# A change to a kernel

A Trainium2 kernel in raw Bass. Each change is traced through the code before it is run; then its result is given, and at the end why.

## The inputs

From the reference program:

~~~python
D_MODEL = 1024
BATCH = 1
SEQ = 1024
DEPTH = 2
GRID_W = 64
N_META = 16
EPS = 1e-6
ATTN_HEADS = 8
ATTN_KV_HEADS = 2
HEAD_DIM = 128
KV_REP = ATTN_HEADS // ATTN_KV_HEADS
ROPE_AXIS_DIM = HEAD_DIM // 2
ROPE_THETA = 10000.0
Q_BLOCK = 128
ATTN_WIDTH = ATTN_HEADS * HEAD_DIM
KV_WIDTH = ATTN_KV_HEADS * HEAD_DIM
S5_WIDTH = D_MODEL
S5_GROUP = 16
S5_GROUPS = S5_WIDTH // S5_GROUP
S5_STATE = 64
EVEN_IN_WIDTH = 2 * ATTN_WIDTH + 2 * KV_WIDTH + 2 * S5_WIDTH
EVEN_SPLITS = (ATTN_WIDTH, ATTN_WIDTH + KV_WIDTH, ATTN_WIDTH + 2 * KV_WIDTH,
               2 * ATTN_WIDTH + 2 * KV_WIDTH, 2 * ATTN_WIDTH + 2 * KV_WIDTH + S5_WIDTH)
MLSTM_WIDTH = 2 * D_MODEL
MLSTM_HEADS = 8
MLSTM_HEAD_V = MLSTM_WIDTH // MLSTM_HEADS
MLSTM_HEAD_QK = MLSTM_HEAD_V // 2
CONV_W = 5
CHUNK = 64
PAD_FRONT = CHUNK - N_META
NEG_BIG = -1e9
N_EVEN = (DEPTH + 1) // 2
N_ODD = DEPTH // 2
kernel_name = 'hybrid_attn_s5_mlstm_encoder'
~~~

The reference program's inputs, by name, type and shape:

~~~text
x: float32 [1, 1024, 1024]
meta_tokens: float32 [16, 1024]
norm_pre: float32 [2, 1024]
norm_post: float32 [2, 1024]
w_in_even: float32 [1, 1024, 4608]
q_norm: float32 [1, 128]
k_norm: float32 [1, 128]
ssm_a_re: float32 [1, 2, 64, 64]
ssm_a_im: float32 [1, 2, 64, 64]
ssm_log_dt: float32 [1, 2, 64]
ssm_b_re: float32 [1, 2, 64, 64, 16]
ssm_b_im: float32 [1, 2, 64, 64, 16]
ssm_c_re: float32 [1, 2, 64, 16, 64]
ssm_c_im: float32 [1, 2, 64, 16, 64]
ssm_d: float32 [1, 1024]
w_glu: float32 [1, 1024, 1024]
b_glu: float32 [1, 1024]
w_out_even: float32 [1, 2048, 1024]
w_in_odd: float32 [1, 1024, 4096]
conv_w: float32 [1, 5, 2048]
conv_b: float32 [1, 2048]
w_q: float32 [1, 8, 256, 128]
w_k: float32 [1, 8, 256, 128]
w_v: float32 [1, 8, 256, 256]
w_igate: float32 [1, 2, 2048, 8]
b_igate: float32 [1, 2, 8]
w_fgate: float32 [1, 2, 2048, 8]
b_fgate: float32 [1, 2, 8]
w_ogate: float32 [1, 2048, 2048]
b_ogate: float32 [1, 2048]
head_norm: float32 [1, 2048]
mlstm_skip: float32 [1, 2048]
w_out_odd: float32 [1, 2048, 1024]
~~~

## The kernel

This version passes the check below. Parts that the changes do not touch are left out, as marked.

~~~python
from contextlib import ExitStack, contextmanager
import math
import numpy as np
import concourse.bass as bass
from concourse import mybir
D = 1024
L = 1040
META = 16
P = 128
KC = D // P
HEADS, KV, HD = 8, 2, 128
G, GP, NS = 64, 16, 64
T = P // GP
CH = L // T
GB = 8
W2 = 2048
MH, MV, MK = 8, 256, 128
# ... lines 18 to 27 left out
PIECES = [(0, 264), (264, 512), (776, 264)]
# ... lines 29 to 41 left out
class Signal:
    def __init__(self, sem, per=1, credit=0):
        self.sem, self.per, self.credit = sem, per, credit
    def start(self, eng):
        eng.sem_inc(self.sem, self.credit)
    def wait(self, eng, i, k):
        eng.wait_ge(self.sem, i * self.per + (k + self.credit))
class Steps:
    def __init__(self, eng, sem):
        self.eng, self.sem, self.n, self.base = eng, sem, 0, 0
    def __call__(self, instruction):
        instruction.then_inc(self.sem, 1)
        self.n += 1
        self.eng.wait_ge(self.sem, self.base + self.n)
# ... lines 56 to 61 left out
    def loop(self, count, per):
        before = self.n
        with self.eng.Fori(0, count) as i:
            self.n, self.base = 0, i * per + before
            yield i
            assert self.n == per, (self.n, per)
        self.n, self.base = before + count * per, 0
def trunk(nc, a, out):
    outer = ExitStack()
    Stage.finished = []
    with outer:
# ... lines 73 to 76 left out
        d = dict(
# ... lines 78 to 82 left out
            tab=dram("tab", G // GB, P, 2, 2, GB // 2 * T * GP),
# ... lines 84 to 90 left out
        given = dict(w=room[:, 0:2 * D].rearrange("p (b n) -> p b n", b=2),
                     x=[room[:, 2 * D + q * 2 * FIRST_COLS:2 * D + (q + 1) * 2 * FIRST_COLS].rearrange(
                         "p (k m) -> p k m", k=2) for q in range(4)],
                     w_loaded=[low.sem(f"w_loaded{b}") for b in range(2)],
                     x_loaded=[low.sem(f"x_loaded{b}") for b in range(4)],
                     raw=room[:, 0:2 * KC * P].rearrange("p (b k n) -> p b k n", b=2, k=KC))
# ... lines 97 to 101 left out
        with ExitStack() as even:
# ... lines 103 to 106 left out
            gates_stored = [se.sem(f"gates_stored{b}") for b in range(2)]
# ... lines 108 to 120 left out
                t["Z"] = Stage(nc, with_z).sb("Z", [P, CH + 1, 2, G])
# ... lines 122 to 126 left out
            given["ready"] = [[], [(glu_stored[b].sem, glu_stored[b].credit + 16 * (KC // 2)) for b in range(2)]]
        with ExitStack() as with_h:
            sh = Stage(nc, with_h)
            h = [sh.sb(n, [P, KC, L], F32R) for n in ("h_hi", "h_lo")]
            units, count = odd_units()
# ... lines 132 to 146 left out
            given["ready"] = [[(hh_stored[b], 16 * count) for b in range(2)] for count in (KC // 2, KC)]
# ... lines 148 to 150 left out
class Stage:
    count = 0
# ... lines 153 to 155 left out
    def sb(self, name, shape, dtype=F32):
        Stage.count += 1
        return self.stack.enter_context(self.nc.sbuf_tensor(f"{name}_{Stage.count}", shape, dtype))
    def ps(self, name, columns):
        Stage.count += 1
        return self.stack.enter_context(self.nc.psum_tensor(f"{name}_{Stage.count}", [P, columns], F32))
    def sem(self, name):
        Stage.count += 1
        self.sems.append(self.nc.alloc_semaphore(f"{name}_{Stage.count}"))
        return self.sems[-1]
    def flag(self, name, per=1, credit=0):
        return Signal(self.sem(name), per, credit)
# ... lines 168 to 181 left out
def constants(nc, top, a, c):
    NA = sum(n for _, n in COLS_A)
    c["ident"] = top.sb("ident", [P, P])
# ... lines 185 to 188 left out
    with stage(nc) as s:
        ra, rb = s.sb("ra", [P, P]), s.sb("rb", [P, P])
        pt = s.ps("pt", 512)
        loaded, turned = s.sem("params_loaded"), s.sem("turned")
        with nc.Block() as block:
            @block.sync
            def _(sp):
                sp.dma_start(c["ident"][:, :], a["ident"]).then_inc(loaded, 16)
                at = 0
                for name, n in COLS_A:
                    c[name] = at
                    sp.dma_start(ra[at:at + n, :], a[name].rearrange("(r p) -> r p", p=P)).then_inc(loaded, 16)
                    at += n
                sp.dma_start(rb[0:CONV * 16, :], a["conv_w"].rearrange("w (r p) -> (w r) p", p=P)).then_inc(loaded, 16)
            @block.vector
            def _(dve):
                nc.vector.memset(c["ones"][:, :], 1.0)
                nc.vector.memset(c["eps"][:, :], EPS)
                dve.wait_ge(turned, 1)
# ... lines 208 to 212 left out
            def _(pe):
                pe.wait_ge(loaded, 16 * (len(COLS_A) + 2))
                nc.tensor.transpose(pt[:, 0:NA], ra[0:NA, :], c["ident"][0:NA, 0:NA])
                nc.tensor.transpose(pt[:, 128:128 + CONV * 16], rb[0:CONV * 16, :],
                                    c["ident"][0:CONV * 16, 0:CONV * 16]).then_inc(turned, 1)
    a_cols = c["cols_a"]
    c["col"] = lambda name, i: a_cols[:, c[name] + i:c[name] + i + 1]
class Weights:
    def __init__(self, nc, s, units, raw, loaded, tiles=None):
# ... lines 222 to 224 left out
        self.raw, self.loaded = raw, loaded
        self.hi, self.lo = s.sb("w_hi", [P, 2, KC, P], F32R), s.sb("w_lo", [P, 2, KC, P], F32R)
        self.split = s.flag("w_split", per=2 * units, credit=4)
        self.used = s.flag("w_used", per=units, credit=2)
        self.steps = s.sem("split_steps")
    def load(self, sp, i, u, source):
        self.split.wait(sp, i, 2 * (u - 1))
        half = self.tiles[u] // 2
        for part in range(2):
            tiles = slice(part * half, (part + 1) * half)
            sp.dma_start(self.raw[:, u % 2, tiles, :], source[:, tiles, :]).then_inc(self.loaded[u % 2][part], 16)
    def split_all(self, gp, turns, ones):
        self.split.start(gp)
        do = Steps(gp, self.steps)
        with do.loop(turns, 2 * self.units) as i:
            for u in range(self.units):
                b, half = u % 2, self.tiles[u] // 2
                for part in range(2):
                    gp.wait_ge(self.loaded[b][part], i * (8 * self.units) + 16 * (u // 2 + 1))
                    if part == 0:
                        self.used.wait(gp, i, u - 1)
                    tiles = slice(part * half, (part + 1) * half)
                    hi, lo, raw = self.hi[:, b, tiles], self.lo[:, b, tiles], self.raw[:, b, tiles]
                    one = ones[:, 0:1].unsqueeze(2).broadcast_to([P, half, P])
                    do(self.nc.gpsimd.tensor_tensor(hi, raw, one, ALU.mult))
                    self.nc.gpsimd.tensor_tensor(lo, raw, hi.bitcast(F32), ALU.subtract).then_inc(self.split.sem, 1)
    def product(self, pe, i, u, region, x, first=True, last=True, between=None):
        b, kc = u % 2, self.tiles[u]
        for k in range(kc):
            if k % (kc // 2) == 0:
                self.split.wait(pe, i, 2 * u + 1 + k // (kc // 2))
            hi, lo = x(k)
            for w, z in ((self.hi, lo), (self.hi, hi), (self.lo, hi)):
                for off, n in PIECES:
                    ins = self.nc.tensor.matmul(region[:, PO + off:PO + off + n], w[:, b, k, :], z[:, off:off + n],
                                                start=(first and k == 0 and w is self.hi and z is lo),
                                                stop=(last and k == kc - 1 and w is self.lo))
            if between is not None and k < kc - 1:
                between(k)
        ins.then_inc(self.used.sem, 1)
        return ins
def pair(x):
    return lambda k: (x[0][:, k, :], x[1][:, k, :])
ROWS = []
# ... lines 269 to 275 stand in the diff
        sp.dma_start(dst[0:META - off, :], a["meta_tokens"][off:META, :]).then_inc(sem, 16)
        sp.dma_start(dst[META - off:m, :], a["x"][0:off + m - META, :]).then_inc(sem, 16)
        return 32
    sp.dma_start(dst[0:m, :], a["x"][off - META:off - META + m, :]).then_inc(sem, 16)
    return 16
def project_rows(nc, a, d, c, w_out, cat, layer, tiles, given, stored, out=None, h=None, then=None, then_sums=None):
    HK, SL, HQ = KC, 3, 2
    NQ = HK // HQ
    NTL = len(tiles)
    groups = [tiles[g:g + SL] for g in range(0, NTL, SL)]
    NG = len(groups)
    W = max(sum(m for _, m in g) for g in groups)
    more = h is not None
    NORMS = 2 if more else 1
    with stage(nc) as s:
        x = h if more else [s.sb(n, [P, HK, L], F32R) for n in ("x_hi", "x_lo")]
        w = [s.sb(n, [P, HK, D], F32R) for n in ("w_hi", "w_lo")]
        wr = given["w"]
        xr = given["x"] + [s.sb("x_raw", [P, HQ, W]) for q in range(len(given["x"]), NQ)]
        part = early = s.sb("part", [P, 2, D])
        resid, y = s.sb("resid", [P, 2, D]), s.sb("y", [P, 2, D])
        sq = wr[:, 0, :]
        gain = s.sb("gain", [P, NORMS, D])
        stat = s.sb("stat", [P, NTL, NORMS, 3])
        if then:
            slot = [then_sums[:, b * 1024:(b + 1) * 1024] for b in range(2)] + [s.ps("slot2", 1024)]
        else:
            slot = [s.ps(f"slot{b}", 1024) for b in range(SL)]
        turn = s.ps("turn", 1024)
        wl = given["w_loaded"]
        wh_done, wl_done, w_used = s.sem("w_hi_done"), s.sem("w_lo_done"), s.sem("w_used")
        xl = given["x_loaded"]
        xh_done, xl_done = s.sem("x_hi_done"), s.sem("x_lo_done")
        summed = s.sem("tile_summed")
# ... lines 310 to 314 left out
        scaled, turned = s.sem("rows_scaled"), s.sem("rows_turned")
# ... lines 316 to 323 left out
        with nc.Block() as block:
            @block.sync
            def _(sp):
# ... lines 327 to 333 left out
                def load_w(at):
                    if at >= 2:
                        sp.wait_ge(wl_done, 2 * (at - 1))
                    sp.dma_start(wr[:, at % 2, :], wv[at]).then_inc(wl[at % 2], 16)
                for sem, count in given["ready"][0]:
                    sp.wait_ge(sem, count)
# ... lines 340 to 352 left out
                for j in range(NORMS):
                    name, at = (("norm_post", layer), ("norm_pre", layer + 1))[j]
                    sp.dma_start(gain[:, j, :], a[name][at * D:(at + 1) * D].unsqueeze(0).broadcast_to([P, D])
                                 ).then_inc(gain_loaded, 16)
                for sem, count in given["ready"][1]:
                    sp.wait_ge(sem, count)
# ... lines 359 to 370 left out
                def fetch(t):
                    off, m = tiles[t]
                    b = t % 2
                    if not more and t == 0:
                        for sem, count in given["res_ready"]:
                            sp.wait_ge(sem, count)
                    sp.wait_ge(part_stored[b], 16 * len(range(b, NTL, 2)))
                    if t >= 2:
# ... lines 379 to 382 left out
                        sp.wait_ge(stored[b], 16 * (t // 2))
# ... lines 384 to 390 left out
                for t, (off, m) in enumerate(tiles):
                    sp.wait_ge(made, t + 1)
                    dst = d["res"][off:off + m, :] if more else out[off - META:off - META + m, :]
                    sp.dma_start(dst, resid[0:m, t % 2, :]).then_inc(stored[t % 2], 16)
                    if t + 2 < NTL:
                        fetch(t + 2)
                if not more:
                    sp.wait_ge(stored[0], 16 * ((NTL + 1) // 2))
                    sp.wait_ge(stored[1], 16 * (NTL // 2))
            @block.gpsimd
            def _(gp):
                for at in range(2 * HK):
                    if at == HK // 2:
                        for sem, count in given["ready"][1]:
                            gp.wait_ge(sem, count)
                    gp.wait_ge(wh_done, at + 1)
                    for n in range(2):
                        cols = slice(n * 512, n * 512 + 512)
                        nc.gpsimd.tensor_tensor(w[1][:, at % HK, cols], wr[:, at % 2, cols],
                                                w[0][:, at % HK, cols].bitcast(F32), ALU.subtract).then_inc(wl_done, 1)
# ... lines 411 to 415 left out
            def _(pe):
# ... lines 417 to 430 left out
                def turn_rows(t):
# ... lines 432 to 435 left out
                    for k in range(KC):
# ... lines 437 to 439 left out
                        if k % 4 == 3:
                            ins.then_inc(turned, 1)
# ... lines 442 to 452 left out
                for hf in range(2):
                    for k in range(1 - hf, HK):
                        pe.wait_ge(xl_done, hf * NG * HK + k + 1)
                        pe.wait_ge(wl_done, 2 * (hf * HK + k + 1))
                        for t in range(SL):
# ... lines 458 to 460 left out
                            if k == HK - 1:
                                ins.then_inc(summed, 1)
                    for t in range(SL, NTL):
# ... lines 464 to 469 left out
                        ins.then_inc(summed, 1)
# ... lines 471 to 481 left out
            def _(act):
                def w_hi(hf, k):
                    at = hf * HK + k
                    act.wait_ge(wl[at % 2], 16 * (at // 2 + 1))
                    if hf:
                        if k < HK - 1:
                            act.wait_ge(w_used, k + 1)
                        else:
                            act.wait_ge(summed, NTL)
                    nc.scalar.activation(w[0][:, k, :], wr[:, at % 2, :], ACT.Copy).then_inc(wh_done, 1)
                def x_hi(hf, g, ks=range(HK)):
                    off, n = group_cols(g)
                    for k in ks:
                        if k % HQ == 0:
                            act.wait_ge(xl[k // HQ], 16 * (hf * NG + g + 1))
                            if hf and k == 0:
                                act.wait_ge(summed, min((g + 1) * SL, NTL))
                        nc.scalar.activation(x[0][:, k, off:off + n], xr[k // HQ][:, k % HQ, 0:n], ACT.Copy).then_inc(xh_done, 1)
                def part_copy(t):
                    m = tiles[t][1]
                    act.wait_ge(summed, t + 1)
                    if t >= 2:
                        act.wait_ge(part_stored[t % 2], 16 * (t // 2))
                    for n in range(2):
                        cols = slice(n * 512, n * 512 + 512)
                        nc.scalar.activation(part[0:m, t % 2, cols], slot[t % SL][0:m, cols],
                                             ACT.Copy).then_inc(part_copied, 1)
# ... lines 509 to 517 left out
                def split_h(t):
                    off, m = tiles[t]
                    for n in range(2):
                        act.wait_ge(turned, 2 * t + n + 1)
                        nc.scalar.activation(h[0][:, 4 * n:4 * n + 4, off:off + m],
                                             turn[:, 512 * n:512 * n + 4 * m].rearrange("p (k t) -> p k t", k=4),
                                             ACT.Copy).then_inc(hi_done, 1)
# ... lines 525 to 555 left out
            def _(dve):
                v = nc.vector
                do = Steps(dve, steps)
                for hf in range(2):
                    for g in range(NG):
                        off, n = group_cols(g)
                        for k in range(HK):
                            dve.wait_ge(xh_done, (hf * NG + g) * HK + k + 1)
                            v.tensor_tensor(x[1][:, k, off:off + n], xr[k // HQ][:, k % HQ, 0:n],
                                            x[0][:, k, off:off + n].bitcast(F32), ALU.subtract).then_inc(xl_done, 1)
# ... lines 566 to 570 left out
                def make(t):
                    off, m = tiles[t]
                    b = t % 2
                    dve.wait_ge(summed, NTL + t + 1)
                    dve.wait_ge(tile_loaded[b], loads_until(t))
                    if more and t >= 2:
                        dve.wait_ge(turned, 2 * t - 2)
                    for n in range(2):
                        cols = slice(n * 512, n * 512 + 512)
                        v.tensor_tensor(y[0:m, b, cols], slot[(NTL + t) % SL][0:m, cols], early[0:m, b, cols],
                                        ALU.add).then_inc(added, 1)
# ... lines 582 to 584 left out
                    v.tensor_tensor(resid[0:m, b, :], y[0:m, b, :], resid[0:m, b, :], ALU.add).then_inc(made, 1)
# ... lines 586 to 589 left out
                def lower(t):
                    off, m = tiles[t]
                    for n in range(2):
                        dve.wait_ge(hi_done, 2 * t + n + 1)
                        v.tensor_tensor(h[1][:, 4 * n:4 * n + 4, off:off + m],
                                        turn[:, 512 * n:512 * n + 4 * m].rearrange("p (k t) -> p k t", k=4),
                                        h[0][:, 4 * n:4 * n + 4, off:off + m].bitcast(F32),
                                        ALU.subtract).then_inc(lo_done, 1)
# ... lines 598 to 602 left out
def s5_tensors(s, room):
    t = {}
    t["B"] = room[:, 0:2 * G * GP].rearrange("p (q g n) -> p q g n", q=2, g=G)
    at = 2 * G * GP
    for name in ("pw_in", "pw_out"):
# ... lines 608 to 615 left out
LN2_HI, LN2_LO = 0.693359375, -2.12194440e-4
PI2_A, PI2_B = 6.28125, 0.0019350051879882812
PI2_C = 2 * math.pi - PI2_A - PI2_B
GIVEN_LOADS = 16 * (6 + T)
def load_given(eng, a, given):
    loaded = given["loaded"]
    for r in range(2):
        rows = slice(r * NS, (r + 1) * NS)
        for q, part in enumerate(("re", "im")):
            eng.dma_start(given["a"][:, q, rows], a["ssm_a_" + part][r]).then_inc(loaded, 16)
        eng.dma_start(given["log_dt"][rows, :],
                      a["ssm_log_dt"][r:r + 1, :].broadcast_to([NS, G])).then_inc(loaded, 16)
    for j in range(T):
        eng.dma_start(given["d"][:, j, :], a["ssm_d"].rearrange("(g p) -> g p", p=GP)).then_inc(loaded, 16)
def load_matrices(eng, a, given):
    for r in range(2):
        rows = slice(r * NS, (r + 1) * NS)
        for q, part in enumerate(("re", "im")):
            eng.dma_start(given["b"][rows, q, :, :],
                          a["ssm_b_" + part][r].rearrange("g n p -> n g p")).then_inc(given["b_loaded"], 16)
            eng.dma_start(given["c"][:, q, :, rows],
                          a["ssm_c_" + part][r].rearrange("(k g) q n -> (g q) k n", k=KC)).then_inc(given["c_loaded"], 16)
def complex_table(eng, do, out, tmp, pw, x, sign, groups=GB):
    v, tt = eng, eng.tensor_tensor
    def p(q):
        return pw[:, q].rearrange("p s g -> p g s").unsqueeze(3).broadcast_to([P, groups, T, GP])
    def y(q):
        return x[:, q].unsqueeze(2).broadcast_to([P, groups, T, GP])
    do.free(tt(tmp[:, 0], p(0), y(0), ALU.mult))
    do(tt(tmp[:, 1], p(1), y(1), ALU.mult))
    do(tt(out[:, 0], tmp[:, 0], tmp[:, 1], ALU.subtract))
    do.free(tt(tmp[:, 0], p(0), y(1 if sign > 0 else 2), ALU.mult))
# ... lines 648 to 750 stand in the diff
    with do.loop(CH // 2, 6) as i:
        for b in range(2):
            now = t["Z"][:, bass.ds(i * 2 + b, 1), :, :]
            nxt = t["Z"][:, bass.ds(i * 2 + (b + 1), 1), :, :].rearrange("p k q g -> p (k q) g")
            gp.sem_inc(turns, 1)
            do(tt(tmp[:, :, :, :], now.broadcast_to([P, 2, 2, G]),
                  t["step"][:, :, :].rearrange("p (o q) g -> p o q g", o=2), ALU.mult))
            do(tt(nxt, nxt, tmp[:, :, 0, :], ALU.add))
            gp.sem_inc(turns, 1)
            do(tt(nxt, nxt, tmp[:, :, 1, :], ALU.add))
TABLE_STEPS = 4 + 2 * 6
def s5_outputs(nc, a, c, d, t, vt, given, heads_stored):
    BACK = (T - 1) * GP
    K = 2 * BACK + GP
    HALF = GB // 2
    NB = G // GB
    with stage(nc) as s:
        us = s.sb("us", [P, 2, GB, CH])
        apart = s.sb("b_apart", [P, 2, 2, GB, 32 + GP])
        diag = s.sb("diag", [GP, G, GP])
        table = s.sb("tab", [P, 4, 2, GB, T, GP])
        kt = s.sb("kt", [32 + GP, GB, K])
        toe = s.sb("toe", [P, 2, GB, P])
        rhs = s.sb("rhs", [P, 2, GB, 2, CH])
        ys = vt[:, :, :, :].rearrange("p t n f -> p (t n f)")[:, 0:2 * GB * CH].rearrange("p (b g c) -> p b g c", b=2, g=GB)
        ends = [s.ps(f"lags{b}", 512) for b in range(2)]
        zero = [s.ps(f"lag_zero{b}", 512) for b in range(2)]
        yp = [s.ps(f"yp{b}", 512) for b in range(4)]
        u_loaded = [s.sem(f"u_loaded{b}") for b in range(2)]
        tab_loaded, set_apart = [s.sem(f"table_loaded{b}") for b in range(4)], s.sem("b_set_apart")
        first_half = s.sem("first_half_loaded")
# ... lines 782 to 787 left out
        uv = d["u"].rearrange("s p g c -> (s p) g c")
        yv = d["y"].rearrange("g p s c -> s p g c")
        ydone = d["y"].rearrange("(j g) p s c -> j (g p) (s c)", j=KC)
        with nc.Block() as block:
            @block.sync
            def _(sp):
                def load_u(n):
                    if n >= 2:
                        sp.wait_ge(done, (n - 1) * GB)
                    sp.dma_start(us[:, n % 2, :, :], uv[:, n * GB:(n + 1) * GB, :]).then_inc(u_loaded[n % 2], 16)
# ... lines 798 to 805 left out
                def load_table(n):
                    if n >= 4:
                        sp.wait_ge(done, (n - 3) * GB)
                    if n == 0:
                        for half in range(2):
                            sp.dma_start(table[:, 0, :, half * HALF:(half + 1) * HALF].rearrange("p q g s f -> p q (g s f)"),
                                         d["tab"][0][:, :, half, :]).then_inc((first_half, tab_loaded[0])[half], 16)
                        return
                    sp.dma_start(table[:, n % 4].rearrange("p q g s f -> p (q g s f)"),
                                 d["tab"][n].rearrange("p q h x -> p (q h x)")).then_inc(tab_loaded[n % 4], 16)
# ... lines 816 to 822 left out
                def load_y(n):
                    sp.wait_ge(y_stored[n % 2], 16 * T * (n // 2 + 1))
                    if n >= 4:
                        sp.wait_ge(lag, 2 * NB)
                    sp.dma_start(given["y"][n], ydone[n]).then_inc(given["y_loaded"][n], 16)
                for n in range(2, NB):
                    windows(n)
                    load_u(n)
                    if n + 2 < NB:
# ... lines 832 to 834 left out
                load_y(NB - 3)
                glu = a["w_glu"].rearrange("(k p) n -> p k n", p=P)
                for b in range(2):
                    for part in range(2):
                        k = slice(part * KC // 2, (part + 1) * KC // 2)
                        sp.dma_start(given["raw"][:, b, k, :], glu[:, k, b * P:(b + 1) * P]
                                     ).then_inc(given["raw_loaded"][b][part], 16)
                sp.wait_ge(y_copied, NB * GB)
                for j in range(1, T, 2):
                    sp.dma_start(yv[j][:, G - GB:G, :], ys[j * GP:(j + 1) * GP, (NB - 1) % 2, :, :]
                                 ).then_inc(y_stored[(NB - 1) % 2], 16)
            @block.vector
            def _(dve):
                v = nc.vector
                do = Steps(dve, steps)
                f, r = slice(0, NS), slice(NS, P)
                def set_b_apart(n):
                    g = slice(n * GB, (n + 1) * GB)
                    if n >= 2:
                        dve.wait_ge(lag, 2 * (n - 1))
                    v.tensor_copy(apart[f, n % 2, :, :, 0:GP], t["B"][f, :, g, :])
                    v.tensor_copy(apart[r, n % 2, :, :, 32:32 + GP], t["B"][r, :, g, :]).then_inc(set_apart, 1)
# ... lines 857 to 859 left out
                do(v.tensor_tensor(diag[:, :, :], t["skip"][0:GP, :].unsqueeze(2).broadcast_to([GP, G, GP]),
                                   c["ident"][0:GP, 0:GP].unsqueeze(1).broadcast_to([GP, G, GP]), ALU.mult))
# ... lines 862 to 880 left out
                for b in range(2):
                    dve.wait_ge(heads_stored[b], 16 * HEADS)
# ... lines 883 to 890 left out
            def _(pe):
                flat = "p t q -> p (t q)"
                def lags(n):
                    for m in range(GB):
                        h, at = m // HALF, m % HALF
                        if m == 0:
# ... lines 897 to 899 left out
                            else:
                                pe.wait_ge(tab_loaded[n % 4], 16 * (n // 4 + 1))
                        if n == 0 and m == HALF:
                            pe.wait_ge(tab_loaded[0], 16)
# ... lines 904 to 907 left out
                            nc.tensor.matmul(zero[h][0:GP, at * GP:(at + 1) * GP], t["B"][:, q, n * GB + m, :],
                                             t["C"][:, 2 * q, n * GB + m, :], start=(q == 0), stop=(q == 1))
# ... lines 910 to 938 left out
            def _(gp):
                rows = slice(NS, P)
                gp.wait_ge(set_apart, 2)
                for b in range(2):
                    gp.wait_ge(heads_stored[b], 16 * HEADS)
# ... lines 944 to 973 left out
class UnitWeights:
    def __init__(self, nc, s, tiles, buffers=2):
# ... lines 976 to 978 left out
        self.loaded = [[s.sem(f"w_loaded{b}{part}") for part in range(2)] for b in range(2)]
        self.split, self.hi_done = s.sem("w_split"), s.sem("w_hi_done")
        self.piece_done = s.sem("piece_done")
    def load(self, sp, u, source):
        half = self.tiles[u] // 2
        for part in range(2):
# ... lines 985 to 987 left out
            sp.dma_start(self.raw[:, u % 2, tiles, :], source[:, tiles, :]).then_inc(self.loaded[u % 2][part], 16)
    def split_half(self, gp, u, part, ones):
        half = self.tiles[u] // 2
        gp.wait_ge(self.loaded[u % 2][part], 16 * (u // 2 + 1))
# ... lines 992 to 998 left out
        self.nc.gpsimd.tensor_tensor(lo, raw, hi.bitcast(F32), ALU.subtract).then_inc(self.split, 1)
    def step(self, pe, u, j, k, bank, x, first=True, last=True):
# ... lines 1001 to 1019 left out
def front(nc, a, c, d, h, t, kr, vt, g_stored):
    NB, NTL, NP = 3, len(ROWS), len(PIECES)
# ... lines 1022 to 1042 left out
    with stage(nc) as s:
# ... lines 1044 to 1053 left out
        more = s.sb("table", [P, 2 * HG * T * GP])
# ... lines 1055 to 1073 left out
        loaded = [s.sem(f"rows_loaded{b}") for b in range(NB)]
        gain_loaded = s.sem("gain_loaded")
        squared, rooted = s.sem("squares_summed"), s.sem("root_done")
        scaled, turned = s.sem("rows_scaled"), s.sem("rows_turned")
# ... lines 1078 to 1089 left out
        tabled, tab_stored = s.sem("table_built"), [s.sem(f"table_stored{b}") for b in range(2)]
        steps = s.sem("dve_steps")
        win = a["w_in_even"].rearrange("(k p) n -> p k n", p=P)
        uv = d["u"].rearrange("s p g c -> g p s c")
# ... lines 1094 to 1099 left out
        with nc.Block() as block:
            @block.sync
            def _(sp):
# ... lines 1103 to 1106 left out
                def load_rows_of(n):
                    if n >= NB:
                        sp.wait_ge(scaled, n - NB + 1)
# ... lines 1110 to 1118 left out
                sp.dma_start(gain, a["norm_pre"][0:D].unsqueeze(0).broadcast_to([P, D])).then_inc(gain_loaded, 16)
# ... lines 1120 to 1126 left out
                def store_tables(u):
                    for n in made_after[u]:
                        sp.wait_ge(tabled, n + 1)
                        kind, m = jobs[n]
                        sp.dma_start(d["tab" if kind == "out" else "tab_in"][m // 2, :, :, m % 2, :], tabs[n % 2].rearrange("p (q x) -> p q x", q=2)).then_inc(tab_stored[n % 2], 16)
# ... lines 1132 to 1154 left out
            def _(pe):
                def turn(n):
                    m = ROWS[n][1]
                    pe.wait_ge(scaled, n + 1)
                    for k in range(KC):
                        if n and k % 4 == 0:
                            pe.wait_ge(hi_done, 2 * n - 1 + k // 4)
                            pe.wait_ge(lo_done, 2 * n - 1 + k // 4)
                        ins = nc.tensor.transpose(bank[k // 4][:, (k % 4) * m:(k % 4 + 1) * m],
                                                  y[0:m, n % 2, k * P:(k + 1) * P], c["ident"][0:m, 0:m])
                        if k % 4 == 3:
                            ins.then_inc(turned, 1)
# ... lines 1167 to 1215 left out
                for n, one in enumerate(rest):
                    if n == 6:
# ... lines 1218 to 1220 left out
                            nc.tensor.transpose(bank[0][:, q * G:(q + 1) * G], a_in[:, q, :], c["ident"][0:G, 0:G])
                        nc.tensor.transpose(bank[0][:, 2 * G:3 * G], d_rows[:, :, :].rearrange("g s p -> g (s p)"),
                                            c["ident"][0:G, 0:G]).then_inc(a_turned, 1)
# ... lines 1224 to 1235 left out
            def _(act):
                def split_h(n):
                    off, m = ROWS[n]
                    for b in range(2):
                        act.wait_ge(turned, 2 * n + b + 1)
                        nc.scalar.activation(h[0][:, 4 * b:4 * b + 4, off:off + m],
                                             bank[b][:, 0:4 * m].rearrange("p (k t) -> p k t", k=4),
                                             ACT.Copy).then_inc(hi_done, 1)
                def piece(u, p):
# ... lines 1245 to 1249 left out
                    if kind == "u":
                        if p == 0 and u >= 2:
                            act.wait_ge(u_stored[b], 16 * GB * (u // 2))
                        nc.scalar.activation(st[:, b, :, off // T:(off + m) // T].rearrange("p s c -> p c s"),
                                             src.rearrange("p (c s) -> p c s", s=T), ACT.Copy).then_inc(read, 1)
                        if p == NP - 1:
                            act.wait_ge(*reads(u, p))
                            for g in range(GB):
                                act.dma_start(uv[u * GB + g], st[g * GP:(g + 1) * GP, b, :, :]).then_inc(u_stored[b], 16)
                    elif kind in "kq":
# ... lines 1260 to 1270 left out
                        act.sem_inc(read, 1)
# ... lines 1272 to 1350 left out
            def _(dve):
# ... lines 1352 to 1376 left out
                def tt(o, i0, i1, op):
                    do(v.tensor_tensor(o, i0, i1, op))
# ... lines 1379 to 1445 left out
                    do.free(v.tensor_copy(t["pw_in"][f, e, :, :], pw[f, T - 1 - e, :, :]))
                    do.free(v.tensor_copy(t["pw_in"][r, e, :, :], pw[r, e, :, :]))
# ... lines 1448 to 1500 left out
                def build(n):
# ... lines 1502 to 1508 left out
                    power, x, sign = ("pw_out", "C", -1) if kind == "out" else ("pw_in", "B", 1)
# ... lines 1510 to 1522 left out
def heads(nc, c, d, kr, vt, t, gates_stored, stored):
    REP = HEADS // KV
    NU, NB = 2 * HEADS, 3
# ... lines 1526 to 1534 left out
        at = (n + 2) * NT + (NT * (i + 1) - 1) // PARTS[n % 2][2]
# ... lines 1536 to 1545 left out
    with stage(nc) as s:
        qf = s.sb("q", [P, L])
        q = s.sb("q_hi", [P, L], F32R), s.sb("q_lo", [P, L], F32R)
        sb = s.sb("prob", [P, NB, NT, WIDE])
# ... lines 1550 to 1558 left out
        tt, found, sp_done = s.sem("maximum_turned"), s.sem("maximum_found"), s.sem("maximum_spread")
# ... lines 1560 to 1569 left out
        with nc.Block() as block:
            @block.sync
            def _(sp):
                def load_q(n):
                    cols = columns(n, 1)
# ... lines 1575 to 1577 left out
                def load_gate(n):
                    cols = columns(n, 1)
# ... lines 1580 to 1590 left out
                for n in range(NU):
                    if n + 4 < NU:
                        load_q(n + 4)
                    cols = columns(n, 1)
# ... lines 1595 to 1685 left out
            def _(act):
                def leading(n):
                    cols = columns(n, 1)
# ... lines 1689 to 1700 left out
                def power(n, j):
# ... lines 1702 to 1731 left out
            def _(dve):
                v = nc.vector
                do = Steps(dve, steps)
                def rest(n):
                    cols = columns(n, 1)
# ... lines 1737 to 1891 left out
def odd_units():
# ... lines 1893 to 1898 left out
    count = len(units)
# ... lines 1900 to 1902 left out
def conv_gates(nc, a, c, d, h, weights, listed, count, raw, sz0, sums, kt_stored, res_stored):
    EDGE = CONV // 2
    N = NT - 1
    F, B = slice(0, MH), slice(32, 40)
    units = listed[0:count]
    at = {unit: u for u, unit in enumerate(units)}
    with stage(nc) as s:
# ... lines 1910 to 1938 left out
        with nc.Block() as block:
# ... lines 1940 to 2028 left out
            def _(act):
# ... lines 2030 to 2074 left out
                for u, (kind, i, b) in enumerate(units):
                    p = MH if kind == "z" else i
                    first, second = kind in "xz" and b == 0, kind in "xz" and b == 1
# ... lines 2078 to 2202 left out
def mlstm_z(nc, a, c, d, h, weights, units, first, hs, raw, sz0, kt_stored, sz_stored, cz_stored):
    LS, WS, FLOOR = 0, 1, 2
    R = 40
    F, B = slice(0, MH), slice(32, 40)
# ... lines 2207 to 2213 left out
    with stage(nc) as s:
# ... lines 2215 to 2217 left out
        cols = s.sb("cols", [P, NT, 3, 64])
# ... lines 2219 to 2250 left out
        root_done, scaled, turned = s.sem("root_done"), s.sem("h_scaled"), s.sem("h_turned")
# ... lines 2252 to 2280 left out
        with nc.Block() as block:
# ... lines 2282 to 2362 left out
            def _(pe):
# ... lines 2364 to 2413 left out
                def turn(j, n):
                    pe.wait_ge(scaled, 3 * j + n + 1)
                    for t in GROUPS[n]:
                        m = TILES[t][1]
                        for f in range(2):
                            if t < N:
                                dst = hp[:, f * 1024 + t * P:f * 1024 + (t + 1) * P]
                            else:
                                dst = kq[:, f * m:(f + 1) * m]
                            last = nc.tensor.transpose(dst, hs[0:m, t, f * P:(f + 1) * P], c["ident"][0:m, 0:m])
                    last.then_inc(turned, 1)
# ... lines 2425 to 2603 left out
            def _(dve):
# ... lines 2605 to 2613 left out
                def add(j, n, dst, src, t, r):
# ... lines 2615 to 2754 left out
    at = {unit: first + u for u, unit in enumerate(order)}
# ... lines 2756 to 2866 left out
def rope_swap():
    swap = np.zeros((HD, HD), np.float32)
    half = HD // 4
    for f in range(HD):
        first = f % (2 * half) < half
# ... lines 2872 to 2909 left out
~~~

## The check

Each version is built for the chip and then run in the instruction-level simulator with its race detector on. The run must end, and the outputs must be finite and agree with the reference within bounds. A version can fail by a data race, a semaphore race, a deadlock, NaN or inf, wrong values, a read of memory that it has not written, or a refusal by the build. The simulator fills memory that was never written with NaN and refuses most reads of bytes that still belong to an earlier tile.

## Change 1, to the kernel above

~~~diff
--- before.py
+++ after.py
@@ -269,7 +269,7 @@
 for _m in (112, 112, 128, 112, 112, 128, 112, 112, 112):
     ROWS.append((sum(n for _, n in ROWS), _m))
 FIRST_COLS = 352
-EARLY = 2
+EARLY = 3
 LAST_ROWS = [(META + i * P, P) for i in range((L - META) // P)]
 def load_rows(sp, a, dst, off, m, sem):
     if off < META:
@@ -648,103 +648,129 @@
     do(tt(tmp[:, 1], p(1), y(0), ALU.mult))
     return tt(out[:, 1], tmp[:, 0], tmp[:, 1], ALU.add if sign > 0 else ALU.subtract)
 def s5_states(nc, c, d, t, gates_stored):
+    NB, HB, TB = G // GB, GB // 2, 4
+    def act_copies(nb, m):
+        return m < 2 or (m == 2 and nb % 2 == 0)
     with stage(nc) as s:
-        us = s.sb("us", [P, G, CH])
-        table = s.sb("tab", [P, 2, 2, GB, T, GP])
+        us = s.sb("us", [P, G // 2, CH])
+        table = s.sb("tab", [P, TB, 2, GB, T, GP])
         tmp = s.sb("tmp", [P, 2, GB, T, GP])
-        wl = s.sb("w_in", [P, GB, 2, P])
-        tp = [s.ps(f"tp{b}", 512) for b in range(2)]
+        wl = s.sb("w_in", [P, 2, GB, 2, P])
+        tp = [s.ps(f"tp{m}", 512) for m in range(4)]
         zp = [s.ps(f"zp{b}", 512) for b in range(4)]
         loaded = [s.sem(f"u_loaded{b}") for b in range(2)]
         tab_loaded = [s.sem(f"table_half{half}_loaded") for half in range(2)]
-        built = s.flag("table_built")
-        turned = s.flag("turned", per=4, credit=8)
-        copied = s.flag("weights_copied", per=4, credit=4)
-        summed = s.flag("summed", per=GB, credit=GB)
-        stored = s.flag("stored", per=GB, credit=GB)
+        built = s.sem("table_built")
+        turned = s.sem("turned")
+        copied = [s.sem(f"weights_copied{m}") for m in range(4)]
+        summed, stored = s.sem("summed"), s.sem("stored")
         steps = s.sem("dve_steps")
         uv = d["u"].rearrange("s p g c -> (s p) g c")
+        def copy_weights(eng, copy, nb, m):
+            eng.wait_ge(turned, 4 * nb + m + 1)
+            if nb >= 2:
+                eng.wait_ge(summed, GB * (nb - 2) + 2 * m + 2)
+            copy(wl[:, nb % 2, 2 * m:2 * m + 2, :, :].rearrange("p g q m -> p (g q m)"),
+                 tp[m][:, :]).then_inc(copied[m], 1)
         with nc.Block() as block:
             @block.sync
             def _(sp):
-                for n in range(G // GB):
+                for n in range(NB):
                     if n < EARLY:
-                        if n:
-                            for half in range(2):
+                        for half in range(2):
+                            if n:
                                 sp.wait_ge(tab_loaded[half], 16 * n)
-                        if n >= 2:
-                            sp.wait_ge(turned.sem, turned.per * (n - 1) + turned.credit)
-                        for half in range(2):
-                            g = slice(half * GB // 2, (half + 1) * GB // 2)
-                            sp.dma_start(table[:, n % 2, :, g].rearrange("p q g s f -> p q (g s f)"),
+                            sp.dma_start(table[:, n, :, half * HB:(half + 1) * HB].rearrange("p q g s f -> p q (g s f)"),
                                          d["tab_in"][n][:, :, half, :]).then_inc(tab_loaded[half], 16)
                     if n >= 2:
                         sp.wait_ge(loaded[n % 2], 16 * (n // 2))
-                    g = slice(n * GB, (n + 1) * GB)
-                    sp.dma_start(us[:, g, :], uv[:, g, :]).then_inc(loaded[n % 2], 16)
+                    if n >= NB // 2:
+                        sp.wait_ge(summed, GB * (n - NB // 2 + 1))
+                    g, at = slice(n * GB, (n + 1) * GB), n % (NB // 2) * GB
+                    sp.dma_start(us[:, at:at + GB, :], uv[:, g, :]).then_inc(loaded[n % 2], 16)
             @block.vector
             def _(dve):
                 do = Steps(dve, steps)
+                tt = nc.vector.tensor_tensor
+                def table_step(n, i):
+                    g = slice(n * GB, (n + 1) * GB)
+                    q, second = divmod(i, 3)
+                    if i == 0 and n >= TB:
+                        dve.wait_ge(turned, 4 * (n - TB + 1))
+                    if second == 2:
+                        do(tt(table[:, n % TB, q], tmp[:, 0], tmp[:, 1], ALU.add if q else ALU.subtract))
+                        if q:
+                            dve.sem_inc(built, 1)
+                        return
+                    power = t["pw_in"][:, :, second, g].rearrange("p s g -> p g s").unsqueeze(3)
+                    x = t["B"][:, second ^ q, g, :].unsqueeze(2)
+                    do(tt(tmp[:, second], power.broadcast_to([P, GB, T, GP]), x.broadcast_to([P, GB, T, GP]), ALU.mult))
                 do.free(nc.vector.memset(t["Z"][:, 0, :, :], 0.0))
-                with do.loop((G // GB - EARLY) // 2, 12) as i:
-                    for b in range(2):
-                        n = i * 2 + b + EARLY
-                        turned.wait(dve, n, -4)
-                        g = bass.ds(n * GB, GB)
-                        do(complex_table(nc.vector, do, table[:, b], tmp,
-                                         t["pw_in"][:, :, :, g].rearrange("p s q g -> p q s g"),
-                                         t["B"][:, :, g, :], 1))
-                        dve.sem_inc(built.sem, 1)
+                for b in range(2):
+                    dve.wait_ge(gates_stored[b], 16 * HEADS)
+                def some_steps(first, count):
+                    for at in range(first, min(first + count, 6 * (NB - EARLY))):
+                        table_step(EARLY + at // 6, at % 6)
+                for nb in range(NB):
+                    for m in range(4):
+                        if nb:
+                            some_steps(5 * nb + m, 1)
+                        if not act_copies(nb, m):
+                            copy_weights(dve, nc.vector.tensor_copy, nb, m)
+                    if nb:
+                        some_steps(5 * nb + 4, 1)
+                    else:
+                        some_steps(0, 5)
             @block.tensor
             def _(pe):
-                turned.start(pe)
-                summed.start(pe)
                 f, r = slice(0, NS), slice(NS, P)
-                for nb in range(G // GB):
-                    b = nb % 2
-                    if nb >= EARLY:
-                        built.wait(pe, nb - EARLY, 1)
-                    for m in range(4):
-                        if nb < EARLY and m % 2 == 0:
-                            pe.wait_ge(tab_loaded[m // 2], 16 * (nb + 1))
-                        copied.wait(pe, nb, m - 1)
-                        for n in range(4):
-                            g, q = 2 * m + n // 2, n % 2
-                            last = nc.tensor.transpose(tp[m % 2][:, n * P:(n + 1) * P],
-                                                       table[:, b, q, g].rearrange("p s q -> p (s q)"), c["ident"][:, :])
-                        last.then_inc(turned.sem, 1)
-                    copied.wait(pe, nb, 4)
-                    pe.wait_ge(loaded[b], 16 * (nb // 2 + 1))
+                def turn(nb, m):
+                    if nb < EARLY:
+                        pe.wait_ge(tab_loaded[m // 2], 16 * (nb + 1))
+                    else:
+                        pe.wait_ge(built, nb - EARLY + 1)
+                    if nb:
+                        pe.wait_ge(copied[m], nb)
+                    for n in range(4):
+                        g, q = 2 * m + n // 2, n % 2
+                        last = nc.tensor.transpose(tp[m][:, n * P:(n + 1) * P],
+                                                   table[:, nb % TB, q, g].rearrange("p s q -> p (s q)"), c["ident"][:, :])
+                    last.then_inc(turned, 1)
+                for m in range(4):
+                    turn(0, m)
+                for nb in range(NB):
+                    pe.wait_ge(loaded[nb % 2], 16 * (nb // 2 + 1))
                     for g in range(GB):
-                        stored.wait(pe, nb, g - 3)
+                        n = GB * nb + g
+                        pe.wait_ge(copied[g // 2], nb + 1)
+                        if n >= 4:
+                            pe.wait_ge(stored, n - 3)
                         for q in range(2):
                             cols = slice(q * CH, (q + 1) * CH)
-                            nc.tensor.matmul(zp[g % 4][f, cols], wl[:, g, q, f], us[:, nb * GB + g, :],
+                            nc.tensor.matmul(zp[n % 4][f, cols], wl[:, nb % 2, g, q, f], us[:, n % (G // 2), :],
                                              start=True, stop=True)
-                            last = nc.tensor.matmul(zp[g % 4][r, cols], wl[:, g, q, r], us[:, nb * GB + g, ::-1],
+                            last = nc.tensor.matmul(zp[n % 4][r, cols], wl[:, nb % 2, g, q, r], us[:, n % (G // 2), ::-1],
                                                     start=True, stop=True)
-                        last.then_inc(summed.sem, 1)
+                        last.then_inc(summed, 1)
+                        if g % 2 and nb + 1 < NB:
+                            turn(nb + 1, g // 2)
             @block.scalar
             def _(act):
-                copied.start(act)
-                stored.start(act)
+                def copy(out, given):
+                    return nc.scalar.activation(out, given, ACT.Copy)
                 for b in range(2):
                     act.wait_ge(gates_stored[b], 16 * HEADS)
-                with act.Fori(0, G // GB // 2) as i:
-                    for b in range(2):
-                        nb = i * 2 + b
-                        for m in range(4):
-                            turned.wait(act, nb, m + 1)
-                            summed.wait(act, nb, 2 * m + 2 - GB)
-                            nc.scalar.activation(wl[:, 2 * m:2 * m + 2, :, :].rearrange("p g q m -> p (g q m)"),
-                                                 tp[m % 2][:, :], ACT.Copy).then_inc(copied.sem, 1)
-                        for g in range(GB):
-                            summed.wait(act, nb, g + 1)
-                            gg = bass.ds(nb * GB + g, 1)
-                            nc.scalar.activation(
-                                t["Z"][:, 1:CH + 1, :, gg].rearrange("p c q g -> p q (c g)"),
-                                zp[g % 4][:, 0:2 * CH].rearrange("p (q c) -> p q c", q=2),
-                                ACT.Copy).then_inc(stored.sem, 1)
+                for m in range(4):
+                    if act_copies(0, m):
+                        copy_weights(act, copy, 0, m)
+                for n in range(G):
+                    nb, g = divmod(n, GB)
+                    act.wait_ge(summed, n + 1)
+                    nc.scalar.activation(t["Z"][:, 1:CH + 1, :, n:n + 1].rearrange("p c q g -> p q (c g)"),
+                                         zp[n % 4][:, 0:2 * CH].rearrange("p (q c) -> p q c", q=2),
+                                         ACT.Copy).then_inc(stored, 1)
+                    if g % 2 and nb + 1 < NB and act_copies(nb + 1, g // 2):
+                        copy_weights(act, copy, nb + 1, g // 2)
 def s5_scan(nc, gp, t, tmp, steps, turns):
     do = Steps(gp, steps)
     tt = nc.gpsimd.tensor_tensor
~~~

### Trace

1. The hunks in order.
   - `EARLY` goes from 2 to 3.
   - `us` drops to [P, 32, 130], `table` grows to four slots, and `wl` gets two buffers.
   - `tp` goes from two banks to four, next to four `zp` banks.
   - `built`, `turned`, `summed` and `stored` become plain counters, and `copied` becomes four counters.
   - SP gains a wait on `summed` for `us` reuse.
   - DVE builds tables in `table_step` pieces, copies some weights, and waits on `gates_stored`.
   - PE interleaves `turn(nb+1, m)` with the products.
   - ACT is unrolled and shares the weight copies.

2. Space. Old bytes per partition are 33280 + 16384 + 8192 + 8192 = 66048. New bytes are 16640 + 32768 + 8192 + 16384 = 73984, a growth of 7936. The other live tensors are mostly in left-out lines, so no total can be formed. PSUM is 4 + 4 tiles of 512 fp32, exactly the 8 banks that the Trainium skill's PSUM page gives. Any other PSUM tensor alive here would be on a left-out line; none shows.

3. `EARLY = 3` and the producer of `tab_in`. `front` stores through `d["tab" if kind == "out" else "tab_in"][m // 2, :, :, m % 2, :]`, driven by `jobs`. The size of `tab_in`, the list `jobs` and the final wait on `tab_stored` are left out. SP here reads `d["tab_in"][n]` for n = 0, 1, 2. The printed lines do not show whether every place follows the constant.

4. SP table loads. For n = 0 both halves go to slot 0. For n = 1 each half first waits for 16, and for n = 2 for 32, so each semaphore has one DMA in flight. PE takes `tab_loaded[m // 2], 16 * (nb + 1)` and m = 0, 1 read g = 0..3, which is half 0. Slots 0, 1 and 2 are distinct, so the dropped `turned` wait for n >= 2 is not needed.

5. `us` ring. Block n lands at `n % 4 * GB`. For n = 4 the wait is `summed` >= 8, which is all of block 0; for n = 7 it is 32, all of block 3. PE reads `us[:, n % 32]` after `loaded[nb % 2]` >= 16*(nb//2+1), and SP has waited for the previous load on that semaphore. MATMULs complete in program order, so the increment on the last product of a group covers the earlier reads. Indices and order agree.

6. Is the table arithmetic still the same? `divmod(i, 3)` gives q = 0: pw0*B0, pw1*B1, subtract; q = 1: pw0*B1, pw1*B0 through `second ^ q`, add. The old `complex_table` with sign 1 does that. `t["pw_in"][:, :, second, g]` is [p, s, g], turned to p g s, the same view as before. Output `table[:, n % TB, q]` is [P, 8, 8, 16]. Each piece goes through `do`, which waits for its own increment, so `tmp` has neither a stale read nor an early overwrite, and `dve.sem_inc(built, 1)` follows the completed add. The Trainium skill's Vector page warns that a same-engine read after write needs a semaphore; `do` supplies it.

7. Are all 30 pieces made? nb = 0 ends with pieces 0..4; nb = 1 makes 5..9; nb = 5 makes 25..29; afterwards `min` empties the range. Tables 3 to 7 finish at pieces 5, 11, 17, 23 and 29, giving `built` 1 to 5. PE asks `nb - EARLY + 1`, 1 to 5. Slot reuse: table 4 waits `turned` >= 4 and table 7 waits >= 16, exactly the transposes of tables 0 and 3.

8. Deadlock, first trips. PE turns (0, 0..3) after the loads. ACT copies m = 0, 1, 2 and DVE copies m = 3. PE product n = 1 then does turn(1, 0), with `copied[0]` >= 1 already met. ACT stores n = 0, 1, then copies (1, 0) at `turned` 5. DVE takes (1, 2) at 7 and (1, 3) at 8.

9. Deadlock, middle and end. PE needs `built` 1 for turn(3, 0), inside block 2; DVE makes piece 5 before copy (1, 2). For turn(5, 0), in block 4, piece 17 comes at DVE nb = 3, m = 2, behind copy (2, 3), which needs `turned` 12 from block 1 and `summed` 8. For turn(7, 0), in block 6, piece 29 follows copy (5, 3), which needs `turned` 24 from block 4 and `summed` 32. Every one of these is earlier in PE's stream. PE's `stored` wait at n needs ACT only through group n-4; ACT's copy after that group needs a turn issued right after an earlier product. At the last block PE issues no turn and ACT no copy, and PE needs `copied[m]` 8, met by copies of the turns issued in block 6. No cycle.

10. Two engines increment `copied[2]`: ACT on even nb, DVE on odd. Can DVE's increment for nb = 1 come before ACT's for nb = 0? DVE waits `turned` >= 7, hence turn(1, 2), which waited `copied[2]` >= 1. For nb = 2 ACT waits 11, behind `copied[2]` >= 2. So the increments are chained and no wait can be met by the wrong one.

11. `wl` reuse. Copy (nb, m) waits `summed` 8*(nb-2) + 2m + 2, the end of groups 2m and 2m+1 in block nb-2. For (2, 0) that is 2; for (7, 3) it is 48. Readers wait `copied[g // 2]` >= nb + 1. Column order (g, q, m) matches the transposes' n = 0..3.

12. PSUM reuse. `zp[n % 4]` waits `stored` >= n - 3, so group n - 4 has been read. `tp[m]` waits `copied[m]` >= nb. ACT and DVE never hold one bank together, since each (nb, m) has one copier. DVE may read PSUM and writes fp32 SBUF, which is legal.

13. `gates_stored`. It guards bytes still being read by earlier stores; formerly only ACT waited before `wl` and Z. Which writes now come before the wait? Only the DVE memset of Z, as before, and SP's loads. Counting from the stage's first tensor, `us` plus slots 0..2 end at 41216; the old unguarded DMA area ended at 49664. `tmp`, slot 3 and the DVE copies come after the new DVE wait. `wl` now starts at 57600 instead of 57856, but its writers have waited. If placement follows order of creation, no new unguarded byte appears.

14. Forecast. Nothing in the printed lines breaks. The riskiest new access is the shared copying into `wl` and from `tp[2]`, closed by `eng.wait_ge(turned, 4 * nb + m + 1)` with PE's wait on `copied[m]`. What remains is the unprinted side: 7936 more bytes of SBUF, and the third `tab_in` table in `front`. A pass is the likelier result.

Verdict before the run: it passes the check (chance of passing: 77 in 100).

### Result

The version passed the check. It also gave the right result on a Trainium2 chip.

## Why change 1 passed

A near version failed with a data race:

~~~text
RaceCondition: Single-core race (core 0)
WRITE(tmp_116) without proper synchronization with prior op READ(work_62) that updates gates_stored0_43 to 128, but this WRITE only waited on gates_stored0_43 >= 112. The prior op is SDMA packets on HWDGE queue of Activation (qActDynamicHW) engines 0,1,2,3,4,5,6,7,8,9,10,11,12,13,14,15 (#86 on engine 0).
Prior Instruction I-4380 : ACT DMACopy wait:S[gated_108]>=45 out=[dt.float32@ga_d_set+931840:[[1040, 128], [1, 1040]]] in=[dt.float32@work_62_set+5200:[[7280, 128], [1, 1040]]] queue=qActDynamicHW mode=Copy oob_is_err=True cce_op=AluOpType.bypass single_packet=False ant_dge_precooked=True  update:S[gates_stored0_43]+=16
[cut]
~~~

From that version to this one:

~~~diff
--- before.py
+++ after.py
@@ -707,4 +707,6 @@
                     do(tt(tmp[:, second], power.broadcast_to([P, GB, T, GP]), x.broadcast_to([P, GB, T, GP]), ALU.mult))
                 do.free(nc.vector.memset(t["Z"][:, 0, :, :], 0.0))
+                for b in range(2):
+                    dve.wait_ge(gates_stored[b], 16 * HEADS)
                 def some_steps(first, count):
                     for at in range(first, min(first + count, 6 * (NB - EARLY))):
~~~

The weak place was the first DVE write of `tmp`, likely `table_step`'s first multiply. The bytes of `tmp` overlap `work_62`, which an earlier stage's ACT-issued DMAs, most likely those of `front` with its `g_stored` argument, still read while storing gates.

Before the change DVE was ordered indirectly. Its `turned.wait(dve, n, -4)` at n = 2 needs 12 less a credit of 8, so four turned groups. The third and fourth needed `copied.wait(pe, nb, m - 1)`, and ACT copied only after its own `gates_stored` wait. The change gives `tp` four banks and drops that wait for block 0, so `turned` reaches 4 without ACT.

The line that holds is `dve.wait_ge(gates_stored[b], 16 * HEADS)`, which is 128, ahead of every table step and DVE weight copy. The near version differs only by lacking that loop. Its message says the write to `tmp_116` had waited only for `gates_stored0_43 >= 112`, while the reading DMA, I-4380, raises it to 128.

The deciding rule comes from the code and the message: an engine that reuses bytes must be ordered after the last DMA that reads them. The Trainium skill's DMA page agrees that only the full increment means the DMA is finished.

The trace in hindsight. The forecast was right. Step 13 decided it: "`tmp`, slot 3 and the DVE copies come after the new DVE wait". It did not follow how `tmp` was ordered before, through `copied` and `turned`. Step 14 named the shared copying into `wl` as riskiest, where the near version's run shows `tmp`. 

Step 2 (space), step 3 (`jobs` and the size of `tab_in`) and step 13's placement by order of creation rested on left-out lines or a guess. The pass settles that the kernel fits and that the third early table is supplied in time. The order of placement itself is not shown.

To carry over. When a change adds PSUM buffers or drops a wait between engines, check each engine that writes reused SBUF for the indirect chain that ordered it after the earlier stage's DMA reads. Where the chain is gone, look for a wait on the full count.
